# A change to a kernel

A Trainium2 kernel in raw Bass. Each change is traced through the code before it is run; then its result is given, and at the end why.

## The inputs

From the reference program:

~~~python
D_MODEL = 1024
BATCH = 1
SEQ = 1024
DEPTH = 1
CHUNK = 64
EPS = 1e-6
SB_HEADS = 8
SB_HEAD_DIM = 64
SB_WIDTH = SB_HEADS * SB_HEAD_DIM
SB_BLOCK = 128
DN_HEADS = 4
DN_HEAD_DIM = 128
DN_WIDTH = DN_HEADS * DN_HEAD_DIM
CONV_WIDTH = 4
DN_CHUNK = CHUNK
ADA_SCALE = 0.3
IN_SIZES = [SB_WIDTH] * 4 + [DN_WIDTH] * 4 + [DN_HEADS] * 2 + [D_MODEL] * 2
IN_COLS = sum(IN_SIZES)
IN_SPLITS = [int(s) for s in np.cumsum(IN_SIZES)[:-1]]
kernel_name = "hybrid_stickbreak_gated_deltanet_block"
_drawn_inputs = setup_inputs
def setup_inputs(seed: int = 0) -> dict:
    key = jax.random.key(seed)
    ks = jax.random.split(key, 16)
    f32 = jnp.float32
    D = D_MODEL
    nrm = lambda k, shape, s: jax.random.normal(k, shape, f32) * s
    dt = jnp.exp(jax.random.uniform(ks[10], (DEPTH, DN_HEADS), f32, math.log(1e-3), math.log(1e-1)))
    return {
        "x": nrm(ks[0], (BATCH, SEQ, D), 1.0),
        "c": nrm(ks[1], (BATCH, D), 1.0),
        "ada_w": nrm(ks[2], (DEPTH, D, 3 * D), ADA_SCALE * D ** -0.5),
        "ada_b": nrm(ks[3], (DEPTH, 3 * D), 0.02),
        "norm_g": 1.0 + nrm(ks[4], (DEPTH, D), 0.02),
        "w_in": nrm(ks[5], (DEPTH, D, IN_COLS), D ** -0.5),
        "sb_q_g": 1.0 + nrm(ks[6], (DEPTH, SB_HEAD_DIM), 0.02),
        "sb_k_g": 1.0 + nrm(ks[7], (DEPTH, SB_HEAD_DIM), 0.02),
        "conv_w": nrm(ks[8], (DEPTH, CONV_WIDTH, 3 * DN_WIDTH), CONV_WIDTH ** -0.5),
        "dn_a_log": jnp.log(jax.random.uniform(ks[9], (DEPTH, DN_HEADS), f32, 1.0, 16.0)),
        "dn_dt_bias": dt + jnp.log(-jnp.expm1(-dt)),
        "dn_norm_g": 1.0 + nrm(ks[11], (DEPTH, DN_HEAD_DIM), 0.02),
        "w_branch_sb": nrm(ks[12], (DEPTH, SB_WIDTH, D), SB_WIDTH ** -0.5),
        "w_branch_dn": nrm(ks[13], (DEPTH, DN_WIDTH, D), DN_WIDTH ** -0.5),
        "w_out": nrm(ks[14], (DEPTH, D, D), D ** -0.5),
    }
def setup_inputs(seed=0):
    import zlib
    import numpy as np
    out = dict(_drawn_inputs(seed))
    spreads = {}
    factors = {'ada_b': 6.337,
     'norm_g': 8.0,
     'sb_q_g': 8.0,
     'sb_k_g': 8.0,
     'dn_a_log': 6.049,
     'dn_dt_bias': 2.745,
     'dn_norm_g': 8.0}
    for name, (base, spread) in spreads.items():
        noise = np.random.default_rng([zlib.crc32(name.encode()), seed]).standard_normal(out[name].shape)
        drawn = base * np.exp(spread * noise) if base else spread * noise
        out[name] = __import__('jax').numpy.asarray(drawn.astype(out[name].dtype))
    for name, factor in factors.items():
        out[name] = (out[name] * factor).astype(out[name].dtype)
    return out
~~~

## The kernel

This version passes the check below. Parts that the changes do not touch are left out, as marked.

~~~python
from contextlib import ExitStack
import numpy as np
import concourse.bass as bass
from concourse import mybir
F32 = mybir.dt.float32
F32R = mybir.dt.float32r
ALU = mybir.AluOpType
ACT = mybir.ActivationFunctionType
X = mybir.AxisListType.X
P = 128
EPS = 1e-6
MASKED = -(2.0 ** 100)
EXP_MAX = 40.0
KB = 1024
# ... lines 15 to 28 left out
def hybrid_block(nc, x, c, ada_w, ada_b, norm_g, w_in, sb_q_g, sb_k_g, conv_w, dn_a_log, dn_dt_bias,
                 dn_norm_g, w_branch_sb, w_branch_dn, w_out, const, out, upto=99):
    _, S, D = x.shape
    ST, KT = S // P, D // P
# ... lines 33 to 36 left out
    DNH = DNW // DND
    TAPS = conv_w.shape[1]
    assert (S, D, HD, DND, TAPS) == (1024, 1024, 64, 128, 4) and SBW == DNW == 512
    PAIRS = SBH // 2
# ... lines 41 to 47 left out
    COL_MDN = COL_MSB + D
    ctx = ExitStack()
    with ctx:
# ... lines 51 to 53 left out
        class Region:
            def __init__(self, start, end):
                self.at, self.end = start, end
            def __call__(self, name, shape, dt=F32):
                t = nc.alloc_sbuf_tensor_at(name, shape, dt, offset=base + self.at)
                self.at += (int(np.prod(shape[1:])) * 4 + 31) // 32 * 32
                assert self.at <= self.end, (name, self.at, self.end)
                return t
        def sem(name):
            return ctx.enter_context(nc.semaphore(name))
        psum = ctx.enter_context(nc.psum_tensor("psum", [P, 8, 512], F32))
        def bank(i):
            return psum[:, i, :]
        kept = Region(0, 72 * KB)
        hhi = kept("hhi", [P, KT, S], F32R)
        hturn = Region(kept.at, kept.end)("hturn", [P, KT, S])
# ... lines 70 to 73 left out
        gate = kept("gate", [P, D])
# ... lines 75 to 82 left out
        REND = size
        WB = 2 * DNH
        r = Region(R0, REND)
        rows = r("rows", [P, 3, ST, SBW])
        over_rows = Region(R0, r.at)
        xrow = over_rows("xrow", [P, ST, D])
        ada = Region(R0 + 24 * KB, R0 + 48 * KB)("ada", [P, 3, KT, 2, P])
# ... lines 90 to 92 left out
        over_h = Region(r.at, r.at + 16 * KB)
# ... lines 94 to 97 left out
        r.at = over_h.at
        adag = r("adag", [P, 2, KT, P])
        gacc = r("gacc", [P, D])
        sq1 = r("sq1", [P, 2, SBW])
        adab = r("adab", [33, D])
# ... lines 103 to 110 left out
        nt1 = r("nt1", [P, 2, ST * SBH])
        rstd1 = r("rstd1", [P, ST, SBH])
        r = Region(R0 + 48 * KB, R0 + 96 * KB)
        qk = r("qk", [P, 2, 3, 2, S], F32R)
        vsh = [Region(R0 + (73 + 8 * i) * KB, R0 + (81 + 8 * i) * KB)(f"vsh{i}", [P, ST, 256]) for i in range(2)]
        vE = Region(R0 + 90 * KB, R0 + 92 * KB)("vE", [ST, SBW])
        r = Region(R0 + 96 * KB, R0 + 116 * KB)
        w3raw = r("w3raw", [P, KT, P])
        w3hl = r("w3hl", [P, 2, 2, KT, P], F32R)
        w3hi, w3lo = w3hl[:, :, 0], w3hl[:, :, 1]
        rowsr = Region(R0, R0 + 48 * KB)("rowsr", [P, 3, ST, SBW], F32R)
        w3x = [rowsr[:, i, :, P:2 * P] for i in range(2)]
        zst2 = rows[:, 0, 0:4, 0:P]
        NC, NW = 4, 6
        r = Region(R0 + 108 * KB, REND)
        stick = r("stick", [P, NC, S])
        wTs = r("wTs", [P, NW - 3, 4, P])
        wT_slots = [wTs[:, i] for i in range(NW - 3)] + [rows[:, 0, 4:8, 0:P], rows[:, 1, 0:4, 0:P], rows[:, 1, 4:8, 0:P]]
        ost = r("ost", [P, 2, P])
        vTe = r("vTe", [P, PAIRS, ST])
        floor = r("floor", [P, S])
        r = Region(R0, R0 + 96 * KB)
        dnT = r("dnT", [P, CT, S])
        xpad = r("xpad", [P, 2, TAPS - 1 + S])
        cacc = r("cacc", [P, 2, S])
        low = Region(R0 + 48 * KB, R0 + 96 * KB)
        high = Region(R0 + 116 * KB, REND)
        W4 = [P, DNH, P]
        NB = ST * DNH
        zst = high("zst", [P, 2, 512])
        inv = low("inv", [P, NB, P])
        AT = low("AT", [P, ST] + W4[1:])
        X32 = low("X32", [P, NB, 32])
# ... lines 144 to 150 stand in the diff
        unused = Region(high.at, high.end)("unused", [P, 2] + W4[1:])
        rhs = high("rhs", W4)
        xs = high("xs", W4)
        xr = high("xr", W4)
        qs4 = high("qs4", W4)
        outer = Region(high.at, high.end)("outer", [P, 240])
        kr = high("kr", [P, 2] + W4[1:])
        c4raw = high("c4raw", [P, 3, P])
        small4 = lambda name, n: high(name, [P, n, ST, DNH])
        ss4, y4, rn4 = small4("ss4", 2), small4("y4", 2), small4("rn4", 2)
        nt4 = [small4(f"nt4{i}", 2) for i in range(2)]
        dec4 = small4("dec4", 3)
        c4 = small4("c4", 5)
# ... lines 164 to 169 stand in the diff
        ohi = r("ohi", [P, 2 * ZT, S], F32R)
        olo = r("olo", [P, 2 * ZT, S], F32R)
        r = Region(R0 + 16 * KB, R0 + 80 * KB)
        oraw = r("oraw", [P, 2 * ZT, S])
        zraw = r("zraw", [P, 2 * ZT, S])
        sg = Region(R0 + 80 * KB, R0 + 96 * KB)("sg", [P, 2, 2, S])
        w7hi = [Region(R0, R0 + 16 * KB)("w7hi0", [P, KT, 512], F32R),
                Region(R0 + 16 * KB, R0 + 32 * KB)("w7hi1", [P, KT, 512], F32R)]
        w7lo = [Region(R0 + 120 * KB, REND)("w7lo0", [P, KT, 512], F32R),
                Region(R0 + 32 * KB, R0 + 48 * KB)("w7lo1", [P, KT, 512], F32R)]
        w7raw = [Region(R0 + 120 * KB, REND)("w7raw0", [P, KT, 512]),
                 Region(R0 + 32 * KB, R0 + 48 * KB)("w7raw1", [P, KT, 512])]
        r = Region(R0 + 48 * KB, R0 + 64 * KB)
        xres = r("xres", [P, 4, 512])
        res = r("res", [P, 4, 512])
        o_dram = nc.dram_tensor("o_scratch", (ZT, P, S), F32, kind="Internal").ap()
        v_dram = nc.dram_tensor("v_scratch", (1 + S, SBW), F32, kind="Internal").ap()
        m_dram = nc.dram_tensor("m_scratch", (P, NB, P), F32, kind="Internal").ap()
        i_dram = nc.dram_tensor("i_scratch", (2, P, 32, 32), F32, kind="Internal").ap()
        z_dram = nc.dram_tensor("z_scratch", (2 * ZT + 2 * KT, P, S), F32, kind="Internal").ap()
        phase_end = sem("phase_end")
        act_chain, dve_chain = sem("act_chain"), sem("dve_chain")
        chained = {}
        def link(eng, chain, ins):
            chained[chain.name] = chained.get(chain.name, 0) + 1
            ins.then_inc(chain, 1)
            eng.wait_ge(chain, chained[chain.name])
        def end_phase(eng, n):
            eng.drain().then_inc(phase_end, 1)
            eng.wait_ge(phase_end, 5 * n)
        def newton(dve, total, scale, eps, y, tmp, outp, factor=1.0):
            a, b = tmp
            link(dve, dve_chain, nc.vector.tensor_scalar(a, total, scale, eps, ALU.mult, ALU.add))
# ... lines 203 to 206 left out
        def three(out_, lh, ll, rh, rl, first, last):
            nc.tensor.matmul(out_, lh, rh, start=first, stop=False)
            nc.tensor.matmul(out_, lh, rl, start=False, stop=False)
            return nc.tensor.matmul(out_, ll, rh, start=False, stop=last)
        def cast(ap):
            return ap.bitcast(F32)
# ... lines 213 to 239 left out
        def sp_0(sp):
# ... lines 241 to 255 left out
            def load_ada(kt):
# ... lines 257 to 262 left out
                for part in range(2):
                    n0 = D * part + P * kt
                    sp.dma_start(ada_of(kt)[:, :, part], ada_v[:, :, n0:n0 + P]).then_inc(ada_in[kt % 3], 16)
# ... lines 266 to 299 left out
        def mod_cols(part, n=1):
            return bank(7)[:, SAME * part:SAME * part + n]
        def modulation(pe, kt):
            if kt:
                pe.wait_ge(mod_ok, kt)
            if kt == 1:
                have_ada(pe, kt)
                for part in range(2):
                    for k in range(KT):
                        t = nc.tensor.matmul(mod_cols(part, SAME), ada_of(kt)[:, k, part],
# ... lines 310 to 313 left out
            for part in range(2):
                t = nc.tensor.matmul(mod_cols(part), macc[:, kt % 2, P * part:P * part + P], ones[:, 0:1],
                                     start=True, stop=True)
            t.then_inc(mod_mm, 1)
        def act_0(act):
# ... lines 319 to 321 left out
            def norm(half):
# ... lines 323 to 330 left out
                link(act, act_chain, nc.scalar.activation(y0[:, a:b], ss0[:, a:b], ACT.Ln, bias=eps_ap[:, 0:1],
                                                          scale=1.0 / D))
# ... lines 333 to 366 left out
        def scale_rows(dve, half):
            a, b = ST // 2 * half, ST // 2 * (half + 1)
            dve.wait_ge(y_ok, half + 1)
            link(dve, dve_chain, newton(dve, ss0[:, a:b], 1.0 / D, EPS, y0[:, a:b], (nt0[:, 0], nt0[:, 1]),
# ... lines 371 to 374 left out
        def dve_0(dve):
# ... lines 376 to 383 left out
            def low_h(kt):
                dve.wait_ge(hf_ok, kt + 1)
                nc.vector.tensor_tensor(hlo[:, kt], hst[:, kt % 2], cast(hhi[:, kt]), ALU.subtract).then_inc(hlo_ok, 1)
            def low_w(half):
                dve.wait_ge(w1_hi, half + 1)
                kts = slice(KT // 2 * half, KT // 2 * (half + 1))
                nc.vector.tensor_tensor(w1lo[:, :, kts, 0:256], w1raw[:, :, kts, 0:256], cast(w1hi[:, :, kts, 0:256]),
                                        ALU.subtract).then_inc(w1_lo, 1)
# ... lines 392 to 441 left out
        def low_1(pool, ch):
# ... lines 443 to 445 left out
            nc.gpsimd.tensor_tensor(low_of(ch)[:, :, 0:n], w1raw[:, ch % 2, :, 0:n], cast(high_of(ch)[:, :, 0:n]),
                                    ALU.subtract).then_inc(w1_lo, 1)
        def low_2(dve):
            dve.wait_ge(w1_hi, 3)
            nc.vector.tensor_tensor(w1lo2, w1raw[:, 0, :, 0:256], cast(w1hi2), ALU.subtract).then_inc(w1_lo, 1)
        def pool_0(pool):
            pass
        GG = D // P
# ... lines 454 to 456 left out
        def sp_1(sp):
# ... lines 458 to 461 left out
            for g in range(GG):
# ... lines 463 to 466 left out
                sp.dma_start(adag[:, g % 2], ada_v[:, :, 2 * D + P * g:2 * D + P * g + P]).then_inc(adag_in[g % 2], 16)
# ... lines 468 to 470 left out
            sp.dma_start(adab[0:1, :], ada_b[:, 2 * D:3 * D]).then_inc(par1_in, 16)
# ... lines 472 to 518 left out
        def pe_1(pe):
            first_chunks(pe)
            for ch in range(2, NCH):
# ... lines 522 to 525 left out
                for st in range(ST):
                    n = (ch - 1) * ST + st
                    pe.wait_ge(r_ok, n - 2 if ch == 2 and st < 4 else n - 3)
                    for kt in range(KT):
# ... lines 530 to 534 left out
                        nc.tensor.matmul(bank(n % 4), h_hi, both_of(ch)[:, :, kt], start=kt == 0, stop=False,
                                         skip_group_check=True)
                        t = nc.tensor.matmul(bank(n % 4)[:, 0:256], h_lo, high_of(ch)[:, kt, 0:256], start=False,
                                             stop=kt == KT - 1, skip_group_check=True)
# ... lines 539 to 564 left out
        def dve_1(dve):
# ... lines 566 to 568 left out
            def squares(part):
                for st in range(ST):
                    t = nc.vector.tensor_tensor(sq1[:, st % 2], rows[:, part, st], rows[:, part, st], ALU.mult)
# ... lines 572 to 575 left out
            def normalize(part):
                dve.wait_ge(y1_ok, part + 1)
                link(dve, dve_chain, newton(dve, ss1[:], 1.0 / HD, EPS, y1[:], (nt1[:, 0], nt1[:, 1]),
                                            rstd1[:].rearrange("p s h -> p (s h)")))
                for st in range(ST):
                    v = rows[:, part, st].rearrange("p (h d) -> p h d", d=HD)
                    t = nc.vector.tensor_tensor(v, v, rstd1[:, st, :, None].to_broadcast([P, SBH, HD]), ALU.mult)
                    if part:
                        link(dve, dve_chain, t)
                        t = nc.vector.tensor_tensor(v, v, gain[:, 2, None, :].to_broadcast([P, SBH, HD]), ALU.mult)
                if part:
# ... lines 587 to 662 left out
        def split_lo(pool, i):
# ... lines 664 to 667 left out
            nc.gpsimd.tensor_tensor(lo, w3raw[:], cast(hi), ALU.subtract).then_inc(w3_lo, 1)
# ... lines 669 to 671 left out
        def project(out_, i, half, k0=0, k1=KT, moving=(hhi, hlo), ends=(True, True)):
            hi, lo = weights(i)
            for kt in range(k0, k1):
                for m, (a, b) in enumerate(((hi, 0), (hi, 1), (lo, 0))):
# ... lines 676 to 764 left out
        groups = [[ST * pair + i for i in some] for pair in range(PAIRS) for some in ((0,), (1,), (2,), (3,), (4, 5), (6, 7))]
        group_of = {m: j for j, ms in enumerate(groups) for m in ms}
        ending = {ms[-1]: j for j, ms in enumerate(groups)}
        reader = {t: group_of[n // 2] for (n, a), t in tile_of.items()}
        TURNS = ((1, 0), (1, 1), (0, 1), (0, 0))
# ... lines 770 to 772 left out
        (c2_in, c2_ok, e_in, dv_ok, ve_mm, ve_ok, z_mm, keep_ok, scan_ok, q_mm, fh_ok, fl_ok, dup_ok, t_mm, w_ok,
         v_mm, o_ok) = (sem("a_" + n) for n in (
             "c2_in", "c2_ok", "e_in", "dv_ok", "ve_mm", "ve_ok", "z_mm", "keep_ok", "scan_ok", "q_mm", "fh_ok",
             "fl_ok", "dup_ok", "t_mm", "w_ok", "v_mm", "o_ok"))
# ... lines 777 to 785 left out
        def half_of(u):
            part, half = TURNS[u % 4]
            return u // 4 % 2, part, slice(512 * half, 512 * half + 512)
        def sp_2(sp):
            sp.dma_start(floor[:, S - P:S], const_v[:, 6]).then_inc(c2_in, 16)
            def second_half(u):
                pp, _, cols = half_of(u)
                sp.wait_ge(fh_ok, u + 1)
                sp.dma_start(cast(qk[HD:P, pp, 1, :, cols]), cast(qk[0:HD, pp, 1, :, cols])).then_inc(dup_ok, 16)
# ... lines 795 to 801 left out
            for n in range(NST + 5):
# ... lines 803 to 807 left out
                if n >= 5 and n % 2 and (n - 5) // 2 in ending:
                    for m in groups[ending[(n - 5) // 2]]:
                        pair, qb, _ = steps[2 * m]
                        sp.wait_ge(o_ok, m + 1)
# ... lines 812 to 815 left out
        def pe_2(pe):
            def turn(u):
                part, half = TURNS[u % 4]
# ... lines 819 to 822 left out
                for j in range(4):
                    f = nc.tensor.transpose(turn_bank(u)[:, P * j:P * j + P],
                                            rows[:, part, 4 * half + j, P * (u // 4):P * (u // 4) + P], ident[:, :])
                f.then_inc(q_mm, 1)
            def scores(n):
                pair, qb, head = steps[n]
                if n == PER:
                    pe.wait_ge(c2_ok, 3)
                if n % PER == 0:
                    pe.wait_ge(fl_ok, 4 * pair + 3)
                    pe.wait_ge(dup_ok, 32 * (pair + 1))
                if n % PER == 1:
                    pe.wait_ge(fl_ok, 4 * pair + 4)
                if n >= 2:
                    pe.wait_ge(keep_ok, n - 1)
                q, k_hi, k_lo = (qk[:, pair % 2, i, head] for i in range(3))
                for c0 in range(0, keys(n), 512):
                    c1 = min(c0 + 512, keys(n))
                    z = bank(2 * (n % 2) + c0 // 512)
                    nc.tensor.matmul(z[:, 0:c1 - c0], q[:, P * qb:P * qb + P], k_hi[:, c0:c1], start=True,
                                     stop=False, skip_group_check=True)
                    m = nc.tensor.matmul(z[:, 0:c1 - c0], q[:, P * qb:P * qb + P], k_lo[:, c0:c1], start=False,
                                         stop=True, skip_group_check=True)
                m.then_inc(z_mm, 1)
            def flips(n):
                pe.wait_ge(scan_ok, n + 1)
                for a in chunks(n):
                    t = tile_of[n, a]
                    if t >= 2:
                        pe.wait_ge(w_ok, t - 1)
                    for kb_ in range(4 * a, min(4 * a + 4, steps[n][1] + 1)):
                        f = nc.tensor.transpose(t_cols(n, a)[:, P * (kb_ - 4 * a):P * (kb_ - 4 * a) + P],
                                                stick[:, n % NC, P * kb_:P * kb_ + P], ident[:, :])
                    f.then_inc(t_mm, 1)
            def values(j):
                last = groups[j][-1]
                pair = steps[2 * last][0]
                pe.wait_ge(w_ok, first_tile[2 * last + 2])
                pe.wait_ge(dv_ok, pair + 1)
                pe.wait_ge(ve_ok, 1)
                if last >= 2:
                    pe.wait_ge(o_ok, last - 1)
                for m in groups[j]:
                    qb = steps[2 * m][1]
                    for kb_ in range(qb + 1):
                        for head in range(2):
                            h0 = HD * head
                            v = nc.tensor.matmul(o_cols(m)[h0:h0 + HD],
                                                 rows[:, 2, kb_, P * pair + h0:P * pair + h0 + HD],
                                                 wT_slots[tile_of[2 * m + head, kb_ // 4] % NW][:, kb_ % 4],
                                                 start=kb_ == 0, stop=kb_ == qb, skip_group_check=True)
                v.then_inc(v_mm, 1)
            pe.wait_ge(n1_ok, 1)
            pe.wait_ge(r_ok, (NCH - 2) * ST + 1)
            for u in range(4):
                turn(u)
            fill_2(pe, -1)
            pe.wait_ge(c2_ok, 1)
            scores(0)
            scores(1)
            for n in range(NST + 5):
                if n == 2:
                    pe.wait_ge(e_in, 16)
                    for pair in range(PAIRS):
                        t = nc.tensor.transpose(bank(7)[:, ST * pair:ST * pair + ST], vE[:, P * pair:P * pair + P],
                                                ident[0:ST, 0:ST])
                    t.then_inc(ve_mm, 1)
                if n + 2 < NST:
                    scores(n + 2)
# ... lines 892 to 899 stand in the diff
            def high(u):
                pp, part, cols = half_of(u)
                act.wait_ge(q_mm, u + 1)
                if u == 4:
                    act.wait_ge(dv_ok, PAIRS)
                for head in range(2):
                    t = nc.scalar.copy(qk[0:HD, pp, part, head, cols], turn_bank(u)[HD * head:HD * head + HD])
                t.then_inc(fh_ok, 1)
            def keep(n):
                act.wait_ge(z_mm, n + 1)
                if n >= NC:
                    act.wait_ge(t_mm, first_tile[n - NC + 1])
                nc.scalar.activation(stick[:, n % NC, 0:keys(n)], z_cols(n), ACT.Sigmoid, scale=-1.0).then_inc(keep_ok, 1)
            def copy_w(n, a):
                t = tile_of[n, a]
                act.wait_ge(t_mm, t + 1)
                if t >= NW:
                    act.wait_ge(v_mm, reader[t - NW] + 1)
                w = min(512, keys(n) - 512 * a)
                nc.scalar.copy(wT_slots[t % NW][:, 0:w // P], t_cols(n, a).rearrange("p (a b) -> p a b", b=P)).then_inc(w_ok, 1)
            def copy_out(m):
                pair, qb, _ = steps[2 * m]
                act.wait_ge(v_mm, group_of[m] + 1)
                if m == 0:
                    act.wait_ge(ve_ok, 1)
                if m >= 2:
                    act.wait_ge(o_out[m % 2], 16 * (m // 2))
                nc.scalar.activation(ost[:, m % 2], o_cols(m), ACT.Identity,
                                     bias=vTe[:, pair, qb:qb + 1]).then_inc(o_ok, 1)
            for u in range(4):
                high(u)
            copy_fill_2(act, -1)
# ... lines 932 to 939 stand in the diff
                if turn_at(n) is not None:
                    high(turn_at(n))
                if 1 <= n <= NST:
                    for a in chunks(n - 1):
                        copy_w(n - 1, a)
                copy_fill_2(act, n)
        def dve_2(dve):
            def low(u):
                pp, part, cols = half_of(u)
                dve.wait_ge(fh_ok, u + 1)
                for head in range(2):
                    out_ = qk[0:HD, pp, 2, head, cols] if part else qk[HD:P, pp, 0, head, cols]
                    t = nc.vector.tensor_tensor(out_, turn_bank(u)[HD * head:HD * head + HD],
                                                cast(qk[0:HD, pp, part, head, cols]), ALU.subtract)
                t.then_inc(fl_ok, 1)
            def scan(n):
                dve.wait_ge(keep_ok, n + 1)
                p_ = stick[:, n % NC, 0:keys(n)][:, ::-1]
                nc.vector.tensor_tensor_scan(p_, p_, floor[:, S - keys(n):S][:, ::-1], 1.0, ALU.mult,
                                             ALU.max).then_inc(scan_ok, 1)
            for u in range(4):
                low(u)
            dve.wait_ge(c2_in, 16)
            dve.wait_ge(c2_ok, 2)
            scan(0)
            for n in range(1, NST + 1):
                if n < NST:
                    scan(n)
                if n == 2:
                    dve.wait_ge(ve_mm, 1)
                    nc.vector.tensor_copy(vTe[:].rearrange("p a b -> p (a b)"), bank(7)[:, 0:PAIRS * ST]).then_inc(ve_ok, 1)
                if turn_at(n - 1) is not None:
                    low(turn_at(n - 1))
                if n in (13, 3 * PER):
                    split_hi(dve, 1 if n == 13 else 2)
        def pool_2(pool):
            nc.gpsimd.memset(cast(qk[HD:P, 0, 2]), 0.0).then_inc(c2_ok, 1)
# ... lines 977 to 979 left out
            for pair in range(PAIRS):
                if pair % 2 == 0:
                    pool.wait_ge(v_in[pair // 2], 16)
                v = rows[:, 2, :, P * pair:P * pair + P]
                nc.gpsimd.tensor_tensor(v, vsh[pair // 2][:, :, P * (pair % 2):P * (pair % 2) + P], v,
                                        ALU.subtract).then_inc(dv_ok, 1)
            pool.wait_ge(dv_ok, PAIRS)
            nc.gpsimd.memset(cast(qk[HD:P, 1, 2]), 0.0).then_inc(c2_ok, 1)
            pool.wait_ge(c2_ok, 3)
            pool.wait_ge(q_mm, 8)
            split_lo(pool, 1)
            split_lo(pool, 2)
        names = ("tr sq y n uld vt va D dec G AT mout bin sub iout vin T32 c32 Y32 v32 X64 x64 T64 c64 Y64 v64 ktr kc KS R "
                 "QS qe Y xs xr SU S AV o so oy on OT aOT pre const bias cum e4 state")
        g = {n: sem("g_" + n) for n in names.split()}
        (pad_ok, tap_ok, cv_ok) = (sem("d_" + n) for n in ("pad_ok", "tap_ok", "cv_ok"))
        pre_a, pre_b = sem("pre_a"), sem("pre_b")
        def decays_exp(act):
            act.wait_ge(pre_a, 1)
            nc.scalar.activation(expa[:], alog[:], ACT.Exp)
            nc.scalar.activation(tmpa[:, 0], tmpa[:, 0], ACT.Exp, scale=-1.0)
            link(act, act_chain, nc.scalar.activation(ldec[:], ldec[:], ACT.Exp))
            nc.scalar.activation(ldec[:], ldec[:], ACT.Ln, bias=1.0).then_inc(pre_b, 1)
        def decays_in(dve):
            ch = lambda ins: link(dve, dve_chain, ins)
            b_in, a_in = ba[:, :, 0:DNH], ba[:, :, DNH:2 * DNH]
            t0, t1 = tmpa[:, 0], tmpa[:, 1]
            ch(nc.vector.tensor_scalar(t0, b_in, -80.0, None, ALU.max))
            ch(nc.vector.tensor_tensor(t1, a_in, dtb[:, None, :].to_broadcast([P, ST, DNH]), ALU.add))
            nc.vector.tensor_scalar(ldec[:], t1, EXP_MAX, None, ALU.min).then_inc(pre_a, 1)
            dve.wait_ge(pre_b, 1)
            ch(nc.vector.tensor_tensor(t1, t1, ldec[:], ALU.max))
            ch(nc.vector.tensor_scalar(t0, t0, 1.0, None, ALU.add))
            ch(nc.vector.reciprocal(beta[:], t0))
# ... lines 1014 to 1019 stand in the diff
                have_w3(pe, T3 + i)
                for half in range(2):
                    n = 2 * i + half
                    if n >= 4:
                        pe.wait_ge(pad_ok, n - 3)
                    project(bank(n % 4), T3 + i, half).then_inc(d_mm, 1)
            pe.wait_ge(g["pre"], 1)
            pe.wait_ge(g["const"], 16)
            for j, m in enumerate((c4raw[:, 1], c4raw[:, 2], ones[:])):
                t = nc.tensor.matmul(bank(7)[:, 32 * j:32 * j + 32], m, ldec[:].rearrange("p s h -> p (s h)"),
                                     start=True, stop=True)
            t.then_inc(g["cum"], 1)
        def act_3(act):
            decays_exp(act)
            for i in range(CT + 1):
                if i < CT:
                    for half in range(2):
                        n = 2 * i + half
                        act.wait_ge(d_mm, n + 1)
                        if i == 0 and half == 0:
                            act.wait_ge(tap_ok, 1)
                        if i >= 2 and half == 0:
                            act.wait_ge(tap_ok, 1 + TAPS * (i - 1))
                        nc.scalar.copy(xpad[:, i % 2, TAPS - 1 + 512 * half:TAPS - 1 + 512 * half + 512],
                                       bank(n % 4)).then_inc(pad_ok, 1)
                if i >= 1:
                    act.wait_ge(tap_ok, 1 + TAPS * i)
                    nc.scalar.activation(dnT[:, i - 1, :], cacc[:, (i - 1) % 2], ACT.Silu).then_inc(cv_ok, 1)
        def dve_3(dve):
            nc.vector.memset(xpad[:, :, 0:TAPS - 1], 0.0).then_inc(tap_ok, 1)
            split_hi(dve, T3 + 1)
            decays_in(dve)
# ... lines 1052 to 1069 left out
        def flat(t):
            return t.rearrange("p h d -> p (h d)")
        def by_head(t):
            return t.rearrange("p (h d) -> p h d", h=DNH)
        def along(v):
            return v[:, :, None].to_broadcast(W4)
        def every(m):
            return m[:, None, :].to_broadcast(W4)
        def sp_4(sp):
# ... lines 1079 to 1091 left out
            def inverses_in():
                sp.wait_ge(g["iout"], 32)
                for b in range(4):
                    part = slice(32 * b, 32 * b + 32)
                    sp.dma_start(inv[part, :, part], i_dram[0, part].rearrange("n j i -> j n i")).then_inc(g["vin"], 16)
                    sp.dma_start(X32[part], i_dram[1, part].rearrange("n j i -> j n i")).then_inc(g["vin"], 16)
# ... lines 1098 to 1106 left out
                    to_blocks(1)
                if m == half_tile(AT_HOP) + 1:
                    from_blocks()
                if m == half_tile(AT_BACK):
                    inverses_out()
                if m == half_tile(AT_BACK) + 1:
                    inverses_in()
        def band(b):
            return slice(32 * b, 32 * b + 32)
        def pe_4(pe):
            def z(a, b):
                for n in range(a, b):
                    z_piece(pe, F2 * PIECES + BEFORE + n)
            def back_to_rows(r):
                if r == 1:
                    pe.wait_ge(g["e4"], 1)
                if r >= 2:
                    pe.wait_ge(g["sq"], r - 1)
                for part in range(2):
                    for h in range(DNH):
                        t = nc.tensor.transpose(bank((6 if r % 2 else 0) + part)[:, P * h:P * h + P],
                                                dnT[:, DNH * part + h, P * r:P * r + P], ident[:, :])
                t.then_inc(g["tr"], 1)
            def value_rows(r):
                if r >= 1:
                    pe.wait_ge(g["va"], r)
                for h in range(DNH):
                    t = nc.tensor.transpose(bank(4)[:, P * h:P * h + P], dnT[:, 2 * DNH + h, P * r:P * r + P], ident[:, :])
                t.then_inc(g["vt"], 1)
            def decays(r):
                pe.wait_ge(g["uld"], r + 1)
                if r >= 1:
                    pe.wait_ge(g["dec"], r)
# ... lines 1140 to 1146 stand in the diff
                    pe.wait_ge(g["AT"], r - 1)
                else:
                    pe.wait_ge(g["sq"], ST)
                for h in range(DNH):
                    k_q = dnT[:, h:h + DNH + 1:DNH, P * r:P * r + P][:, ::-1]
                    t = nc.tensor.matmul(psum[:, (6 if r % 2 else 0) + h // 2, 256 * (h % 2):256 * (h % 2) + 256],
                                         dnT[:, DNH + h, P * r:P * r + P], k_q, start=True, stop=True)
                t.then_inc(g["G"], 1)
            def quarter(q):
                return range(NB // 2 * q, NB // 2 * (q + 1))
            def below_32(q):
                if q == 0:
                    pe.wait_ge(g["vin"], 16 * 8)
                for n in quarter(q):
                    for a in (0, 2):
                        t = nc.tensor.matmul(bank(4 + q)[band(a + 1), 32 * (n % 16):32 * (n % 16) + 32],
                                             inv[band(a), n, band(a + 1)], X32[band(a), n, :], start=True, stop=True,
                                             skip_group_check=True)
                t.then_inc(g["T32"], 1)
            def corner_32(q):
                pe.wait_ge(g["c32"], q + 1)
                for n in quarter(q):
                    for a in (0, 2):
                        t = nc.tensor.matmul(bank(6 + q)[band(a), 32 * (n % 16):32 * (n % 16) + 32],
                                             T32[band(a + 1), n, :], inv[band(a + 1), n, band(a + 1)], start=True, stop=True,
                                             skip_group_check=True)
                t.then_inc(g["Y32"], 1)
            def turn_64(e):
                if e == 0:
                    pe.wait_ge(g["v32"], 2)
                else:
                    pe.wait_ge(g["v64"], e)
                for n in range(2 * DNH):
# ... lines 1180 to 1182 left out
            def below_64(e):
# ... lines 1184 to 1186 left out
                for n in range(2 * DNH):
                    t = nc.tensor.matmul(bank(5)[64:P, 64 * n:64 * n + 64], inv[0:64, 2 * DNH * e + n, 64:P], X64[:, n, :],
                                         start=True, stop=True, skip_group_check=True)
                t.then_inc(g["T64"], 1)
            def corner_64(e):
                pe.wait_ge(g["c64"], e + 1)
                for n in range(2 * DNH):
                    t = nc.tensor.matmul(bank(4)[0:64, 64 * n:64 * n + 64], T64[64:P, n, :],
                                         inv[64:P, 2 * DNH * e + n, 64:P], start=True, stop=True, skip_group_check=True)
# ... lines 1196 to 1299 left out
        def act_4(act):
# ... lines 1301 to 1303 left out
            def squares(r):
# ... lines 1305 to 1307 left out
                for part in range(2):
                    for h in range(DNH):
                        t = nc.scalar.activation(unused[:, part, h, :], bank((6 if r % 2 else 0) + part)[:, P * h:P * h + P],
                                                 ACT.Square, accum_out=ss4[:, part, r, h:h + 1])
# ... lines 1312 to 1316 left out
            def decay_exp(r):
                act.wait_ge(g["D"], r + 1)
                nc.scalar.activation(flat(AT[:, r]), bank(5), ACT.Exp).then_inc(g["dec"], 1)
# ... lines 1320 to 1335 left out
            def copy_keys(r):
# ... lines 1337 to 1339 left out
                nc.scalar.copy(flat(kr[:, r % 2]), bank(5)).then_inc(g["kc"], 1)
# ... lines 1341 to 1406 left out
        def dve_4(dve):
# ... lines 1408 to 1434 left out
            def value_rows(r):
                dve.wait_ge(g["vt"], r + 1)
                nc.vector.tensor_tensor(dnT[:, 2 * DNH:CT, P * r:P * r + P], by_head(bank(4)), along(c4[:, 4, r]),
# ... lines 1438 to 1455 left out
                dve.wait_ge(g["KS"], r + 1)
                if r >= 1:
                    dve.wait_ge(g["Y"], r)
                for h in range(DNH):
                    t = nc.vector.scalar_tensor_tensor(out=rhs[:, h, :], in0=bank(0)[:, P * h:P * h + P],
                                                       scalar=c4[:, 0, r, h:h + 1],
                                                       in1=dnT[:, 2 * DNH + h, P * r:P * r + P], op0=ALU.mult, op1=ALU.add)
                t.then_inc(g["R"], 1)
            def new_values(r):
                dve.wait_ge(g["Y"], r + 1)
                if r >= 1:
                    dve.wait_ge(g["AV"], r)
                nc.vector.tensor_tensor(xs[:], by_head(bank(6)), along(c4[:, 3, r]), ALU.mult).then_inc(g["xs"], 1)
                nc.vector.tensor_tensor(xr[:], by_head(bank(6)), along(c4[:, 1, r]), ALU.mult).then_inc(g["xr"], 1)
            def new_state(r):
                dve.wait_ge(g["SU"], r + 1)
                for h in range(DNH):
                    t = nc.vector.scalar_tensor_tensor(out=state[:, h, :], in0=state[:, h, :],
                                                       scalar=dec4[:, 2, r, h:h + 1], in1=bank(7)[:, P * h:P * h + P],
                                                       op0=ALU.mult, op1=ALU.add)
                t.then_inc(g["S"], 1)
            def output(r):
                dve.wait_ge(g["AV"], r + 1)
                dve.wait_ge(g["qe"], r + 1)
                nc.vector.tensor_tensor(dnT[:, 2 * DNH:CT, P * r:P * r + P], by_head(bank(0)), qs4[:], ALU.add
                                        ).then_inc(g["o"], 1)
            def normalize_out():
                dve.wait_ge(g["so"], ST)
                nc.vector.tensor_tensor(sso[:, 0], sso[:, 0], nt4[0][:, 0], ALU.mult).then_inc(g["oy"], 1)
                dve.wait_ge(g["oy"], 2)
                ch(newton(dve, sso[:], 1.0 / DND, EPS, yo[:], (nt4[0][:, 0:1], nt4[1][:, 0:1]), fo[:]))
                ch(nc.vector.tensor_tensor(fo[:, 0], fo[:, 0], rn4[:, 0], ALU.mult))
                for r in range(ST):
# ... lines 1489 to 1494 stand in the diff
            nc.vector.memset(state[:], 0.0).then_inc(g["state"], 1)
            z(-BEFORE, 0)
            z(0, AT_MID)
            norms()
            for r in range(ST):
                at = AT_MID + MID * r
                decayed(r)
                z(at, at + 3)
                value_rows(r)
                z(at + 3, at + MID)
            z(AT_HOP, AT_SOLVE)
            dve.wait_ge(g["bin"], 16 * 4)
            for j in range(30):
                solve_blocks(30 - j)
                z(AT_SOLVE + SOLVE * j // 30, AT_SOLVE + SOLVE * (j + 1) // 30)
            ch(nc.vector.memset(blocks[:, 0].rearrange("p j i -> p (j i)")[:, 0:1024:33], 1.0))
            nc.vector.tensor_copy(blocks[:, 1], blocks[:, 0].rearrange("p j i -> p i j")).then_inc(g["sub"], 1)
            z(AT_BACK, AT_LEVEL)
            at = AT_LEVEL
            z(at, at + 3)
            corner_32(0)
            corner_32(1)
            z(at + 3, at + 10)
            corner_64(0)
            z(at + 10, at + LEVEL)
            for r in range(ST):
                at = AT_SCAN + SCAN * r
                ahead = r // 2 + 1 if r % 2 == 0 and r + 2 < ST else None
                if r == 0:
                    dve.wait_ge(g["iout"], 32)
                right_side(r)
                z(at, at + 3)
                new_values(r)
                z(at + 3, at + 5)
                new_state(r)
                output(r)
                z(at + 5, at + 7)
                if ahead:
                    corner_64(ahead)
                z(at + 7, at + SCAN)
            normalize_out()
            z(AT_TAIL, AT_TAIL + TAIL)
            dve.drain().then_inc(phase_end, 1)
        def pool_4(pool):
            def z(a, b):
# ... lines 1540 to 1559 stand in the diff
        zs_silu, g_ok, ohi_ok, olo_ok = (sem("gz_" + n) for n in ("silu", "g_ok", "ohi", "olo"))
        def left(one_half, gating):
            for m in range(AFTER, 2 * NF):
                for n in range(KT * m, KT * m + KT):
                    one_half(n)
                if m - AFTER < ZT:
                    gating(2 * (m - AFTER))
                    gating(2 * (m - AFTER) + 1)
        def load_gating(sp, step):
            if step < 0:
                return
            if step == 0:
                sp.wait_ge(phase_end, 5 * 3 + 4)
                for s_ in z_out:
                    sp.wait_ge(s_, 16 * 2 * ZT)
            for i in range(2 * step, 2 * step + 2) if step < ZT else ():
                if i >= ZT:
                    sp.wait_ge(zs_silu, i - ZT + 1)
                sp.dma_start(zraw[:, i, :], z_dram[i]).then_inc(z_in[i % ZT], 16)
                if i < ZT:
                    sp.dma_start(oraw[:, i, :], o_dram[i]).then_inc(z_in[i], 16)
            if ZT <= step < ZT + 2:
                kts = slice(KT // 2 * (step - ZT), KT // 2 * (step - ZT + 1))
                sp.dma_start(w7raw[0][:, kts], wout_v[:, kts, 0:512]).then_inc(w7_in[0], 16)
        def act_5(act):
            def silu_z(i):
                act.wait_ge(z_in[i % ZT], 32 if i < ZT else 48)
                nc.scalar.activation(zraw[:, i, :], zraw[:, i, :], ACT.Silu).then_inc(zs_silu, 1)
            def high_part(i):
                act.wait_ge(g_ok, i + 1)
                nc.scalar.copy(ohi[:, i, :], zraw[:, i, :]).then_inc(ohi_ok, 1)
            def gate_act(i):
                silu_z(i)
# ... lines 1593 to 1596 left out
        def dve_5(dve):
# ... lines 1598 to 1605 left out
            def low_part(i):
                dve.wait_ge(ohi_ok, i + 1)
                nc.vector.tensor_tensor(olo[:, i, :], zraw[:, i, :], cast(ohi[:, i, :]), ALU.subtract).then_inc(olo_ok, 1)
# ... lines 1609 to 1656 left out
        def dve_6(dve):
            def high(n):
                dve.wait_ge(yt_ok, n + 1)
                nc.vector.tensor_copy(hhi[:, n // 2, rows_of(n % 2)], sg[:, n // 2 % 2, 0, rows_of(n % 2)]).then_inc(y_hi, 1)
            for n in range(2 * KT):
# ... lines 1662 to 1669 left out
                if n >= 1:
                    high(n - 1)
                if n in (2, 4):
                    split_w7(dve, n // 2 - 1)
            high(2 * KT - 1)
        def pool_6(pool):
            def low(n):
                pool.wait_ge(y_hi, n + 1)
                nc.gpsimd.tensor_tensor(hlo[:, n // 2, rows_of(n % 2)], sg[:, n // 2 % 2, 0, rows_of(n % 2)],
                                        cast(hhi[:, n // 2, rows_of(n % 2)]), ALU.subtract).then_inc(y_lo, 1)
            for n in range(2 * KT):
# ... lines 1681 to 1686 left out
                if n >= 1:
                    low(n - 1)
            low(2 * KT - 1)
        def split_w7(dve, n):
# ... lines 1691 to 1695 left out
            nc.vector.tensor_tensor(w7lo[half][:, kts], raw, cast(w7hi[half][:, kts]), ALU.subtract).then_inc(w7_lo, 1)
# ... lines 1697 to 1743 left out
        def _(sp):
# ... lines 1745 to 1749 left out
            sp.dma_start(c4raw[:], const_v[:, 5:8]).then_inc(g["const"], 16)
# ... lines 1751 to 1756 left out
        def run(eng, *phases):
            for n, phase in enumerate(phases):
# ... lines 1759 to 1788 left out
~~~

## The check

Each version is built for the chip and then run in the instruction-level simulator with its race detector on. The run must end, and the outputs must be finite and agree with the reference within bounds. A version can fail by a data race, a semaphore race, a deadlock, NaN or inf, wrong values, a read of memory that it has not written, or a refusal by the build. The simulator fills memory that was never written with NaN and refuses most reads of bytes that still belong to an earlier tile.

## Change 1, to the kernel above

~~~diff
--- before.py
+++ after.py
@@ -144,7 +144,7 @@
         T32 = low("T32", [P, NB, 32])
         bias4 = low("bias4", [P, 512], F32R)
         state = low("state", W4)
-        uld = Region(low.at, low.end)("uld", [P, 2] + W4[1:])
+        uld = Region(low.at, low.end)("uld", [P, 2] + W4[1:], F32R)
         X64 = low("X64", [64, 2 * DNH, 64])
         T64 = low("T64", [P, 2 * DNH, 64])
         blocks = Region(high.at, high.end)("blocks", [P, 2, 32, 32])
@@ -164,6 +164,9 @@
         sso, yo, fo = small4("sso", 1), small4("yo", 1), small4("fo", 1)
         beta = high("beta", [P, ST, DNH])
         ldec = high("ldec", [P, ST, DNH])
+        ldec_hi = high("ldec_hi", [P, ST, DNH], F32R)
+        ldec_lo = high("ldec_lo", [P, ST, DNH])
+        after = high("after", [P, P], F32R)
         tmpa = high("tmpa", [P, 2, ST, DNH])
         expa = high("expa", [P, DNH])
         r = Region(R0 + 16 * KB, R0 + 80 * KB)
@@ -892,8 +895,8 @@
                 fill_2(pe, n)
                 if turn_at(n) is not None:
                     turn(turn_at(n))
-                if n >= 3 and n % 2 and (n - 3) // 2 in ending:
-                    values(ending[(n - 3) // 2])
+                if n >= 4 and n % 2 == 0 and (n - 4) // 2 in ending:
+                    values(ending[(n - 4) // 2])
                 if 1 <= n <= NST:
                     flips(n - 1)
         def act_2(act):
@@ -932,8 +935,8 @@
             keep(0)
             keep(1)
             for n in range(NST + 6):
-                if n >= 4 and n % 2 == 0 and (n - 4) // 2 in ending:
-                    for m in groups[ending[(n - 4) // 2]]:
+                if n >= 5 and n % 2 and (n - 5) // 2 in ending:
+                    for m in groups[ending[(n - 5) // 2]]:
                         copy_out(m)
                 if n + 2 < NST:
                     keep(n + 2)
@@ -1014,6 +1017,8 @@
             ch(nc.vector.scalar_tensor_tensor(out=ldec[:], in0=t1, scalar=-1.0,
                                               in1=expa[:, None, :].to_broadcast([P, ST, DNH]), op0=ALU.mult,
                                               op1=ALU.mult))
+            ch(nc.vector.tensor_copy(ldec_hi[:], ldec[:]))
+            nc.vector.tensor_tensor(ldec_lo[:], ldec[:], cast(ldec_hi[:]), ALU.subtract)
             dve.drain().then_inc(g["pre"], 1)
         def pe_3(pe):
             for i in range(CT):
@@ -1140,7 +1145,8 @@
                 else:
                     pe.wait_ge(g["bias"], 1)
                 nc.tensor.matmul(bank(5), identr[:], bias4[:], start=True, stop=False, skip_group_check=True)
-                nc.tensor.matmul(bank(5), c4raw[:, 2], flat(uld[:, r % 2]), start=False, stop=True,
+                nc.tensor.matmul(bank(5), after[:], flat(uld[:, 0]), start=False, stop=False, skip_group_check=True)
+                nc.tensor.matmul(bank(5), after[:], flat(uld[:, 1]), start=False, stop=True,
                                  skip_group_check=True).then_inc(g["D"], 1)
             def products(r):
                 if r >= 2:
@@ -1489,6 +1495,7 @@
                     v = dnT[:, 2 * DNH:CT, P * r:P * r + P]
                     nc.vector.tensor_tensor(v, v, along(fo[:, 0, r]), ALU.mult).then_inc(g["on"], 1)
             dve.wait_ge(g["const"], 16)
+            nc.vector.tensor_copy(after[:], c4raw[:, 2])
             for h in range(DNH):
                 t = nc.vector.tensor_copy(bias4[:, P * h:P * h + P], c4raw[:, 0])
             t.then_inc(g["bias"], 1)
@@ -1540,20 +1547,21 @@
                 for n in range(a, b):
                     next_lo(pool, F2 * PIECES + BEFORE + n)
             def log_decays(r):
-                if r >= 2:
-                    pool.wait_ge(g["D"], r - 1)
-                nc.gpsimd.tensor_tensor(uld[:, r % 2], every(c4raw[:, 1]), along(ldec[:, r]), ALU.mult).then_inc(g["uld"], 1)
+                if r >= 1:
+                    pool.wait_ge(g["D"], r)
+                for m, part in enumerate((cast(ldec_hi[:, r]), ldec_lo[:, r])):
+                    t = nc.gpsimd.tensor_tensor(uld[:, m], every(c4raw[:, 1]), along(part), ALU.mult)
+                t.then_inc(g["uld"], 1)
             z(-BEFORE, 0)
             pool.wait_ge(g["pre"], 1)
             pool.wait_ge(g["const"], 16)
             log_decays(0)
-            log_decays(1)
             z(0, AT_MID)
             for r in range(ST):
                 at = AT_MID + MID * r
+                if r + 1 < ST:
+                    log_decays(r + 1)
                 z(at, at + MID)
-                if r + 2 < ST:
-                    log_decays(r + 2)
             z(AT_HOP, AT_TAIL + TAIL)
             pool.drain().then_inc(phase_end, 1)
         z_in = [sem(f"z_in{i}") for i in range(ZT)]
~~~

### Trace

1. The diff, in order.
 - `uld` becomes F32R; address and shape `[P, 2, 4, 128]` stay.
 - `ldec_hi` (F32R), `ldec_lo` and `after` (F32R) enter `high`; `tmpa` and `expa` move up.
 - `pe_2`: `values` for the group ending at m moves from n = 2m+3 to n = 2m+4. This touches `wT_slots`, `o_cols`, `v_mm`, `w_ok` and `o_ok`.
 - `act_2`: `copy_out` moves from n = 2m+4 to n = 2m+5.
 - `decays_in`: two DVE instructions write `ldec_hi` and `ldec_lo`.
 - `decays`: one matmul into bank 5 becomes two, with `after` stationary and `uld[:, 0]`, `uld[:, 1]` moving.
 - `dve_4`: a copy from `c4raw[:, 2]` to `after`.
 - `pool_4`: the slots of `uld` now mean high and low instead of r parity. The wait becomes `D >= r`, and the calls move.

2. Space in `high`, from R0 + 116 KB = 118784. `zst` 4096, `rhs`, `xs`, `xr`, `qs4` 8192 and `kr` 4096 reach 135168; `c4raw` reaches 136704. The small tiles follow: 768 + 512 + 384 + 640 + 384 + 128 + 128 = 2944, giving 139648. The additions are 128 + 128 + 512 = 768, then `tmpa` 256 and `expa` 32. The end moves from R0 + 139936 to R0 + 140704. R0 and `size` are in left-out lines, so the margin cannot be formed. This remains a residual risk, not a finding.

3. Do the new bytes collide with a live buffer? `ldec_hi` starts at R0 + 139648. Phase 2's `floor` ends at 108 KB + 16 KB + 6 KB + 1 KB + 128 + 4 KB = 138368, and `w7lo0` ends at 136 KB = 139264. Both lie below. `blocks`, `unused` and `outer` are views that begin at earlier `high.at` values and span at most 8 KB from 120 KB, so they end far below. No printed overlap.

4. `uld` in `low`: 48 KB + `inv` 16 + `AT` 16 + `X32` 4 + `T32` 4 + `bias4` 2 + `state` 2 gives 92 KB, and 4 KB fits to 96 KB. `X64` and `T64` alias it, as 2 KB + 2 KB. They belong to the 64-level solve, after the MID loop. The old version also covered both slots, so the address range has not widened; `g["D"]` at 8 is still the last read of `uld`.

5. `decays_in`. `ldec` is finished by a `ch(...)`. `ch(nc.vector.tensor_copy(ldec_hi[:], ldec[:]))` increments the chain and waits, so the subtraction reads landed bytes through `cast(ldec_hi[:])`. The subtraction itself carries no increment, but `dve.drain().then_inc(g["pre"], 1)` follows. The Trainium skill's PSUM page states that a drain waits for the engine to go fully idle. Pool waits `g["pre"]` >= 1 before `log_decays(0)`. Both parts are written before they are read.

6. `after`. It is copied after `dve.wait_ge(g["const"], 16)` and before the four `bias4` copies; only the last increments `g["bias"]`. PE at r = 0 waits `g["bias"]` >= 1. Does this cover an instruction five places earlier? The skill's VectorE page says the next operation does not start until the pipe empties, while warning that this is not a visibility fence for an immediate dependent. Here the dependent is another engine, behind a completion increment attached to a later engine instruction, with three further copies between. The copy of `after` is covered, and `after` has no later writer.

7. Operand rules. The stationary `after[:]` is 128×128 F32R, produced by a DVE write under that dtype. The moving `flat(uld[:, m])` is 128×512 F32R, written by Pool under that dtype. The first matmul uses `identr` and `bias4`, with `bias4` F32R. Output is one 2 KiB bank. Pool inputs `c4raw`, `ldec_hi` and `ldec_lo` are all SBUF; `cast` makes the high part read as F32, and `along(part)` receives `[P, 4]`. Legal.

8. Accumulation and values. `start=True` is on the bias matmul, then two with `start=False`, and `stop=True` on the last, which increments `D`. The sum is bias + after·(mask·hi) + after·(mask·lo). `ldec_hi` is already rounded to F32R; `ldec_lo` is the small remainder. If the masks `c4raw[:, 1]` and `[:, 2]` hold 0 and 1, whose contents are not printed, the product with hi is exact and only lo is rounded. The decay stays close to the former fp32 product.

9. `uld` reuse by counts. r = 0: Pool writes both halves, `uld` = 1; PE waits `uld` >= 1, then `D` = 1. r = 1: Pool waits `D` >= 1, writes, `uld` = 2. r = 7: Pool waits `D` >= 7, PE waits `uld` >= 8. Every overwrite follows the matmuls that read the two halves. The two Pool writes carry one increment, on the second. Each core handles its own 16 partitions in program order and completion needs all eight, so the second covers the first. Eight calls: 0, then r + 1 for r = 0..6.

10. Can the earlier Pool wait lock? In trip r, `log_decays(r + 1)` waits `D >= r + 1` before `z(at, at + MID)`. It needs PE to pass `decays(r)` without a low weight split made in that same `z`. At r = 0, `uld` 1 and `bias` suffice on the printed lines; for r >= 1, also `dec` >= r, which ACT raises after `D` >= r. The order in `pe_4` and the body of `next_lo` are left out. The name `next_lo` suggests splits made ahead of use, but that is not a proof; no printed cycle exists.

11. Phase 2: does delaying `values` starve the six wT slots? The order of `qb` is left out. The passing grouping fits descending `qb`: singles 7, 6, 5, 4 have four tiles each (two heads, two chunks), and pairs (3, 2), (1, 0) also four. An ascending order would put eight tiles in (6, 7), more than six slots, and would lock even before the change. Group j then holds tiles 4j..4j+3.

12. Trace for a single group ending at m. By PE trip 2m+4, flips through step 2m+2 are issued, up to tile 4j+5. That flip needs `w_ok` >= 4j+4, so tile 4j+3 copied; its slot needs tile 4j−3, read by group j−1, already issued. Tiles 4j+4 and 4j+5 reuse 4j−2 and 4j−1, again group j−1. Tile 4j+6 needs group j, but it belongs to step 2m+3, whose flips follow `values` in trip 2m+4. No cycle.

13. Double group, pair-local last = 7: at n = 18 flips reach step 16, tiles 24 and 25, which replace 18 and 19 of group 4. Fine. Last = 5: n = 14, step 12 adds tile 20 only. Fine.

14. ACT side. `copy_out(m)` at 2m+5 waits for `values` at PE trip 2m+4. That PE trip's `scores(2m+6)` needs `keep(2m+4)`, issued in ACT trip 2m+2. The `w_ok` count needs copies of step 2m+1, ACT trip 2m+2. Both precede. The next `values`, single m+1 at 2m+6, needs `o_ok` >= m, from copy m−1 at trip 2m+3. Across pairs, `values(8)` at n = 20 needs `o_ok` >= 7, met at ACT trip 19. SP's output already uses n = 2m+5.

15. First and last: m = 0 runs at n = 4, after the `vE` transposes at n = 2. m = 31 runs at n = 66, below NST + 5 = 69; its copy runs at n = 67, below 70. All groups are visited. `turn_bank` and `o_cols` are left out; the `values` to `copy_out` spacing is unchanged and `v_mm` and `o_ok` guard the reads.

16. Weighing. No printed line gives a certain fault. The riskiest new access is Pool's overwrite of the now single-generation `uld`, closed by `pool.wait_ge(g["D"], r)` against the increment on the second matmul. Remaining risks are a Pool–PE cycle through unseen `next_lo`, and the unseen limit behind 768 bytes. The forecast is a pass.

Verdict before the run: it passes the check (chance of passing: 80 in 100).

### Result

The version failed with a data race.

~~~text
PsumBankConflict: PSUM bank conflict (core 0): PE WRITE(psum) and the earlier Activation READ(psum) both use PSUM bank 7, partitions 0-31, and nothing orders them: the earlier instruction is Activation instruction #143 and engine PE is only synchronized with Activation instructions through #142.
Prior Instruction I-6487 : ACT Activation wait:S[a_ve_ok]>=1 out=[dt.float32@ost_97_set:[[256, 128], [1, 128]]] in=[dt.float32@psum_set+3584:[[4096, 128], [1, 128]], dt.float32@vTe_98_set+7:[[32, 128], [1, 1]], 1, 0] func=ActivationFunctionType.Identity  update:S[a_o_ok]++1
Current Instruction I-1722 :  PE Matmult wait:S[a_ve_ok]>=1 out=[dt.float32@psum_set+3712:[[4096, 64], [1, 128]]] in=[dt.float32@rows_62_set+4096:[[12288, 128], [1, 128]], dt.float32@rows_62_set+8192:[[12288, 128], [1, 64]]] start_tensor_calc=True stop_tensor_calc=False tile_size=(128, 64) tile_position=(0, 0) 
~~~

## Trying a fix

The message names two accesses to PSUM bank 7. Prior: ACT's read at psum+3584 with bias vTe+7, which is `copy_out(0)`. Current: PE's write at psum+3712, with moving rows+4096, slot 4, hence tile 4: the first matmul of `values(1)`, m = 1. Columns differ, the bank does not. For m = 1 `if last >= 2` skips `o_ok`. Formerly `copy_out(0)` opened ACT trip 4, before the copies of tiles 6 and 7 there, so `w_ok >= 8` covered it. The changed `copy_out` schedule puts it in trip 5, after those copies. Every single-block group has this gap, since `last - 1` omits the preceding block's copy. PE must wait for all blocks before the group: `o_ok >= groups[j][0]`. Placing it in `values` keeps the new schedule.

~~~diff
--- before.py
+++ after.py
@@ -864,6 +864,6 @@
                 pe.wait_ge(dv_ok, pair + 1)
                 pe.wait_ge(ve_ok, 1)
-                if last >= 2:
-                    pe.wait_ge(o_ok, last - 1)
+                if groups[j][0]:
+                    pe.wait_ge(o_ok, groups[j][0])
                 for m in groups[j]:
                     qb = steps[2 * m][1]
~~~

Each group's matmuls now follow every earlier `copy_out`; for pairs the count is unchanged. For single m, the wait in PE trip 2m+4 needs ACT trip 2m+3, whose `copy_out(m - 1)` needs PE trip 2m+2 or, after a pair, the same spacing. ACT trip 2m+2 needs nothing later from PE, so no cycle appears. Hidden faults remain possible in the unseen `pe_4` order, `next_lo` and the added 768 bytes; a pass is more likely. Chance of passing: 82 in 100.

The patched version passed the check.

The run confirms that the changed wait closes the reported conflict and that the new order does not deadlock; it was not run on a chip. The patch cures the fault, keeps the moved schedule, and forbids only the overlap of a single block's `values` with the preceding block's `copy_out`. The message shows that overlap in bank 7 for blocks 0 and 1. That later neighbouring blocks also share a bank rests on the left-out `o_cols`. "Every single-block group has this gap" is too wide: m = 0 has no earlier copy. Tiles 6 and 7 and the count 8 rest on left-out numbering. No other printed place needs the mend.

## Why change 1 failed

The deciding rule is bank × 32-partition quadrant, disjoint columns included; it comes from the message and the Trainium skill's PSUM page. Before the change, ACT's strict FIFO put the read ahead of copies that `values(1)` already counted through `w_ok`. That page measures a PE write against a ScalarE read as `PSUM_COLLISION` with wrong reads, so an overlap would harm a chip (not run).

The trace in hindsight. Step 15 went wrong, and step 14 stopped short. Step 14 counted correctly that values for single m+1 "needs `o_ok` >= m, from copy m−1", but tested this only for deadlock. It never asked what ordered copy m itself before that write. Step 15 then closed with "the `values` to `copy_out` spacing is unchanged and `v_mm` and `o_ok` guard the reads". `v_mm` orders a copy after its own values; it does not hold back the next group's matmul. Step 16 then called the `uld` overwrite the riskiest new access and left this PSUM pair out of its risks.

Spacing between the moved pair was unchanged, but `copy_w` and its `w_ok` did not move. Listing ACT trips 4 and 5 beside `pe.wait_ge(w_ok, first_tile[2 * last + 2])` shows the lost order. The `ve_ok` wait in `values`, whose matmuls do not read `vTe`, with `bank(7)` read into `vTe` before it, pointed to bank 7 for the outputs.

A small slip in step 6: `after` is written four instructions before the incrementing copy, not five. Another in step 3: `outer` begins at R0 + 128 KB, so it lies outside the 8 KB from 120 KB, though it still ends below the new tiles.

To carry over. When a PSUM reader is moved later on its queue, recheck which semaphore orders it before the next access by another engine to the same bank × quadrant. A wait on another, unmoved instruction may have covered it only through queue position.
